# A change to a kernel

A Trainium2 kernel in raw Bass. Each change is traced through the code before it is run; then its result is given, and at the end why.

## The inputs

From the reference program:

~~~python
D_MODEL = 1024
BATCH = 1
SEQ = 256
DEPTH = 1
POOL_WIDTH = D_MODEL // 2
POOL_GROUPS = 4
POOL_GROUP_DIM = POOL_WIDTH // POOL_GROUPS
POOL_WINDOWS = (2, 4, 8, 16)
N_HEADS = 8
HEAD_DIM = 64
ATTN_WIDTH = N_HEADS * HEAD_DIM
ROT_DIM = HEAD_DIM // 4
ROPE_THETA = 500000.0
IDX_HEADS = 8
IDX_DIM = 64
TOPK_MAX = 256
Q_BLOCK = 128
N_BRANCH = 2
D_FF = 2816
CONV_WIDTH = 3
EPS = 1e-6
IN_SPLITS = (POOL_WIDTH, ATTN_WIDTH, ATTN_WIDTH, ATTN_WIDTH,
             IDX_HEADS * IDX_DIM, IDX_DIM, IDX_HEADS, N_BRANCH * D_MODEL)
D_IN = POOL_WIDTH + 3 * ATTN_WIDTH + IDX_HEADS * IDX_DIM + IDX_DIM + IDX_HEADS + N_BRANCH * D_MODEL
DEPTH_2 = 2
CTX_LEN = 256
GRID_W = 64
N_HEADS_2 = D_MODEL // HEAD_DIM
CONV_CH = D_MODEL // 2
FOURIER_CH = D_MODEL // 2
FOURIER_GROUP = 64
WIN_ROWS = 8
WIN_COLS = 16
D_FF_2 = 4 * D_MODEL
N_MOD = 6
_drawn_inputs = setup_inputs
def setup_inputs(seed=0):
    out = dict(first_inputs(seed))
    for name, value in second_inputs(seed + 1).items():
        if name != "x":
            out[name + "_2"] = value
    return out
def setup_inputs(seed=0):
    import zlib
    import numpy as np
    out = dict(_drawn_inputs(seed))
    spreads = {}
    factors = {'conv_b': 3.897,
     'norm_mix_g_2': 5.655,
     'norm_mlp_g_2': 37.856,
     'na_q_g_2': 200.0,
     'na_k_g_2': 200.0,
     'na_rpb_2': 200.0,
     'ctx_2': 8.0,
     'c_ctx_2': 8.0,
     'na_w_qkv_2': 8.0,
     'na_w_out_2': 8.0}
    for name, (base, spread) in spreads.items():
        noise = np.random.default_rng([zlib.crc32(name.encode()), seed]).standard_normal(out[name].shape)
        drawn = base * np.exp(spread * noise) if base else spread * noise
        out[name] = __import__('jax').numpy.asarray(drawn.astype(out[name].dtype))
    for name, factor in factors.items():
        out[name] = (out[name] * factor).astype(out[name].dtype)
    return out
~~~

## The kernel

This version passes the check below. Parts that the changes do not touch are left out, as marked.

~~~python
import numpy as np
import concourse.bass as bass
from concourse import mybir
P = 128
D = 1024
EPS = 1e-6
BIG = -3.0e38
GONE = -3.4e38
DFF1 = 2816
IN_CHUNKS = 38
WEIGHTS = {
    "w_in": (8, IN_CHUNKS), "pool_w": (1, 4), "w_pool": (4, 8), "w_attn": (4, 8), "w_out": (8, 8),
    "w_up": (8, 44), "w_down": (22, 8),
    "ab_in": (8, 16), "ab_out": (8, 8), "na_in": (8, 24), "na_out": (8, 8),
    "w1_0a": (8, 16), "w1_0b": (8, 16), "w2_0a": (16, 8), "w2_0b": (16, 8), "w1_1": (8, 32), "w2_1": (32, 8),
# ... lines 16 to 28 left out
N_CONSTS = _columns(CONSTS, [
    ("ones", 128), ("ident", 128), ("perm", 128), ("rope_c", 256), ("rope_s", 256), ("causal", 128),
    ("rcnt", 64), ("blocks", 128)])
N_SEQS = _columns(SEQS, [("cs64", 256), ("c_seq", 512), ("s_seq", 512)])
# ... lines 33 to 42 stand in the diff
BANK_READ = {"w_in": "win", "pool_w": "mix_x", "w_pool": "yp", "w_attn": "ya", "w_out": "wout_r", "w_up": "up_conv",
             "w_down": "down_r", "ab_in": "ab", "ab_out": "about_r", "w1_0a": "r0a", "w2_0a": "d0a_r",
             "w1_0b": "r0b", "w2_0b": "d0b_r", "na_in": "na", "na_out": "nao_r", "w1_1": "r1", "w2_1": "d1_r"}
NRAW, NHI = 9, 4
def weight_plan():
    plan, n = [], 0
    for name in ORDER:
        for _ in range(ADA_BEFORE.get(name, 0)):
            plan.append(("ada", n))
            n += 1
        kt, nt = WEIGHTS[name]
        for u in range(-(-kt * nt // 8)):
            plan.append((name, u))
            first, upto = ADA_AFTER.get(name, (0, 0))
            if u > first and (u - first) % 2 and n < upto:
                plan += [("ada", n), ("ada", n + 1)]
# ... lines 59 to 61 left out
PLAN = weight_plan()
UNIT = {key: i for i, key in enumerate(PLAN)}
SPLIT = [i for i, (name, _) in enumerate(PLAN) if name != "ada"]
SPLIT_AT = {PLAN[i]: s for s, i in enumerate(SPLIT)}
# ... lines 66 to 80 left out
def before(name):
    return range(UNIT[name, 0] - ADA_BEFORE.get(name, 0), UNIT[name, 0])
def split_places():
    hi, lo, n_hi, n_lo = {}, {}, 1, 0
    for i, (name, _) in enumerate(PLAN):
        later = [s for s, at in enumerate(SPLIT) if at >= i][:3 if name == "ada" else 4]
        upto = min(later[-1] + 1 if later else len(SPLIT), sum(at < i + NRAW for at in SPLIT))
        hi[i] = range(n_hi, max(n_hi, upto))
        n_hi = max(n_hi, upto)
        ahead = max(n_hi - 1, sum(at <= i for at in SPLIT))
        lo[i] = range(n_lo, max(n_lo, ahead))
        n_lo = max(n_lo, ahead)
    return hi, lo
def mm_counts():
    unit_done, chunk_done, n = {}, {}, 0
    for i, (name, u) in enumerate(PLAN):
        if name == "ada":
# ... lines 98 to 106 left out
            if unit_end:
                unit_done[i] = n
# ... lines 109 to 114 stand in the diff
    return CHUNK_DONE[name, WEIGHTS[name][1] - 1]
IN_TURN = {
# ... lines 117 to 126 left out
    "square_sum": [("n0_sum", 1), ("n1_sum", 1), ("nc_sum", 1), ("nx_sum", 1), ("ng_sum", 1), ("m0_sum", 1), ("na_sum", 1),
# ... lines 128 to 140 left out
class Waits:
    def __init__(self, eng):
        self.eng, self.met = eng, {}
    def wait_ge(self, signal, n):
        n += signal.base
        if n > self.met.get(signal.stem, 0):
            self.eng.wait_ge(signal.sem, n)
            self.met[signal.stem] = n
class Signal:
    def __init__(self, stem, sem, base=0):
        self.stem, self.sem, self.base, self.n = stem, sem, base, 0
# ... lines 152 to 154 left out
class Signals:
    def __init__(self, nc):
        self.nc, self.made = nc, {}
        for stem, turns in IN_TURN.items():
            sem, base = nc.alloc_semaphore("s_" + stem), 0
# ... lines 160 to 173 left out
def launch_program(nc, dram, out):
# ... lines 175 to 178 left out
    MUL, ADD, SUB, MAXOP, MINOP = ALU.mult, ALU.add, ALU.subtract, ALU.max, ALU.min
    S = Signals(nc)
# ... lines 181 to 187 left out
    raw = [sb(f"raw{i}", 1024) for i in range(NRAW)]
    wlo = [sb(f"wlo{i}", 1024, f32r, at=base + 4096 * i) for i in range(NRAW)]
    whi = [sb(f"whi{i}", 1024, f32r) for i in range(NHI)]
    R = sb("R", 8 * 512).rearrange("p (c t) -> p c t", c=8)
# ... lines 192 to 200 left out
    ada = sb("ada", 2 * 96).rearrange("p (l v c) -> p l v c", l=2, v=2)
# ... lines 202 to 207 left out
    sq = [sb(f"sq{i}", 512) for i in range(2)]
# ... lines 209 to 212 left out
    ssum = sb("ssum", 512)
# ... lines 214 to 217 left out
    ps = [nc.alloc_psum_tensor(f"ps{i}", [P, 512], f32)[:, :] for i in range(8)]
# ... lines 219 to 221 left out
    def const(name, i=0, n=None):
        at, m = CONSTS[name]
        n = m if n is None else n
        return con[:, at + i:at + i + n]
# ... lines 226 to 230 left out
    LEFT, RIGHT, WHOLE = slice(0, 256), slice(256, 512), slice(0, 512)
    def plain(ap):
        return ap.bitcast(f32)
# ... lines 234 to 301 left out
    def sync_program(e):
        w = Waits(e)
        def load(i):
            name, u = PLAN[i]
            cols = dram[name].shape[2]
            if i >= NRAW:
                w.wait_ge(S("mm"), UNIT_DONE[i - NRAW])
# ... lines 309 to 311 left out
            e.dma_start(raw[i % NRAW][:, :cols], dram[name][u]).then_inc(S(f"load{i % NRAW}").sem, 16)
        def load_bias(h):
            w.wait_ge(S("mm"), end_of("w2_0b"))
# ... lines 315 to 342 left out
    def tensor_program(e):
        w = Waits(e)
        bank6 = [None]
        def linear(name, T, acts, hi_ready, lo_ready, first=None, during=None, following=None, midway=None,
# ... lines 347 to 349 left out
            for n in range(begin, nt):
                T_, acts_, hi_, lo_ = first if n < early else (T, acts, hi_ready, lo_ready)
# ... lines 352 to 354 left out
                if g >= 3:
                    signal, count = bank_left(*CHUNKS[g - 3])
                    w.wait_ge(S(signal), count)
                for k in range(kt):
                    blk = n * kt + k
                    s = SPLIT_AT[name, blk // 8]
                    c = blk % 8 * 128
                    w_hi = whi[s % NHI][:, c:c + 128]
                    w_lo = wlo[SPLIT[s] % NRAW][:, c:c + 128]
                    ah, al = acts_(k)
                    ah, al = ah[:, :Tn], al[:, :Tn]
                    last = k == kt - 1
                    end = blk % 8 == 7
                    w.wait_ge(S("whi"), s + 1)
# ... lines 369 to 375 stand in the diff
                                lo_(x)
                                m = e.matmul(o, whi[s % NHI][:, 128 * x:128 * x + 128], acts_(x)[1][:, :Tn],
                                             start=False, stop=x == 7)
                            m.then_inc(S("mm").sem, 1)
# ... lines 380 to 386 stand in the diff
                    if last and during:
                        during(n)
                    if midway and k == kt // 2 - 1:
# ... lines 390 to 395 stand in the diff
            return wait
        def ready_low(v_signal, p_signal, per):
# ... lines 398 to 406 left out
        def ada_unit(i):
            iu = UNIT["ada", i]
            l, quad, k, pair = i // 48, i // 16 % 3, i // 2 % 8, i % 2
            slot = iu % NRAW
            w.wait_ge(S(f"load{slot}"), 16 * (iu // NRAW + 1))
# ... lines 412 to 414 left out
            for j in range(2):
                q = 32 * (2 * pair + j)
                m = e.matmul(ps[7][q:q + 32, :], cond[:, k, :], raw[slot][:, 512 * j:512 * j + 512],
                             start=k == 0, stop=k == 7)
            m.then_inc(S("mm").sem, 1)
        def ada_following(name, u):
            i = UNIT[name, u] + 1
# ... lines 422 to 429 stand in the diff
            w.wait_ge(S("ada_copy"), quad + 1)
            free6()
# ... lines 432 to 435 left out
        def written(name, n):
            if (name, n) in ADA_WRITTEN:
                ada_turned(ADA_WRITTEN[name, n])
        def row_sum(bank, total, last, part_signal, part, square_signal, square, done):
            w.wait_ge(S(part_signal), part)
# ... lines 441 to 456 stand in the diff
                m = e.matmul(ps[5][:, k], const("ones"), ssum[:, k], start=True, stop=True)
            m.then_inc(S(st + "_row").sem, 1)
        w.wait_ge(S("ones"), 16)
        for h in range(2):
            w.wait_ge(S("squares"), h + 1)
            for c in range(4):
                m = e.matmul(ps[4][:, :256], const("ones"), squares[h][:, 256 * c:256 * c + 256],
                             start=h == 0 and c == 0, stop=h == 1 and c == 3)
        m.then_inc(S("n0_sum").sem, 1)
        def index_heads(b, first):
            nk = 128 * (b + 1)
            for h in range(first, first + 4):
# ... lines 469 to 503 left out
        def during_in(n):
            m = n - 1
            if m in ROPE:
# ... lines 507 to 510 left out
                e.matmul(ps[6][:, :256], const("perm"), tmp[j % 2][:, :256], start=True, stop=True).then_inc(S("rope_mm").sem, 1)
# ... lines 512 to 526 left out
            written("w_in", n)
        def after_in(u):
# ... lines 529 to 533 left out
            ada_following("w_in", u)
        linear("w_in", 256, lambda k: (Ahi[:, k], Alo[:, k]), ready("n0_hi"), ready("n0_lo"), during=during_in,
               following=after_in, first=(256, lambda k: (E_hi[:, k], E_lo[:, k]), ready("e0_hi"), ready("e0_lo")))
        s = SPLIT_AT["pool_w", 0]
        w_hi, w_lo = whi[s % NHI], wlo[SPLIT[s] % NRAW]
        for n in range(4):
            g = CHUNK_AT["pool_w", n]
            o = ps[g % 3][:, :256]
            signal, count = bank_left(*CHUNKS[g - 3])
            w.wait_ge(S(signal), count)
            w.wait_ge(S("whi"), s + 1)
            w.wait_ge(S("B_hi"), n + 1)
# ... lines 546 to 552 stand in the diff
        linear("w_out", 256, lambda k: (Ahi[:, k], Alo[:, k]), ready("Z_hi"), ready("Z_lo"),
               following=lambda u: ada_following("w_out", u))
        def during_up(n):
            if n == 0:
                row_sum(ps[4][:, :256], ssum[:, :256], sq[1][:, :256], "n1_part", 6, "n1_sq", 8, "n1_sum")
            written("w_up", n)
        linear("w_up", 256, lambda k: (Ahi[:, k], Alo[:, k]), ready("n1_hi"), ready("n1_lo"), during=during_up,
               following=lambda u: ada_following("w_up", u),
               first=(256, lambda k: (E_hi[:, k], E_lo[:, k]), ready("e1_hi"), ready("e1_lo")))
# ... lines 562 to 564 left out
        linear("w_down", 256, lambda k: Hc(k, 256), ready("H_hi"), ready("H_lo"), following=after_down)
        row_sum(ps[5][:, :256], ssum[:, :256], sq[0][:, :256], "nx_part", 6, "nx_sq", 8, "nx_sum")
        w.wait_ge(S("nc_v"), 1)
        row_sum(ps[4][:, :256], ssum_g, sq[1][:, :256], "ng_part", 6, "ng_sq", 8, "ng_sum")
# ... lines 569 to 589 left out
        ada_before("ab_in")
        linear("ab_in", 512, lambda k: (Ahi[:, k], Alo[:, k]), n2_hi, n2_lo, during=during_ab,
               following=lambda u: ada_following("ab_in", u))
# ... lines 593 to 604 left out
        def C_lo(k):
            w.wait_ge(S("C_lo" if k < 4 else "D_lo"), k % 4 + 1)
# ... lines 607 to 622 stand in the diff
                w.wait_ge(S("na_bank"), b - 1)
            else:
                w.wait_ge(S("na_t"), 16)
            return ps[4 + b % 2]
        def head_sum(j, src, T, n):
            w.wait_ge(S("na"), n + 1)
            o = turn_bank("norm", j)[:, :T]
            e.matmul(o, const("blocks"), src, start=True, stop=True).then_inc(S("hn_sum").sem, 1)
# ... lines 631 to 661 left out
        def during_na(n):
            m = n - 1
            if 0 <= m < 24:
# ... lines 665 to 667 left out
                else:
                    w.wait_ge(S("na"), m + 1)
# ... lines 670 to 674 left out
            written("na_in", n)
# ... lines 676 to 683 left out
        linear("na_in", lambda n: 256 if NA_CHUNKS[n][0] == "q" else 512, lambda k: (Ahi[:, k], Alo[:, k]), ready("na_hi", 2),
               ready_low("na_lo", "na_lp", 2), during=during_na, midway=lambda n: after_na(n - 1))
        def out_part(n, pairs):
            g, s = CHUNK_AT["na_out", n], SPLIT_AT["na_out", n]
            o = ps[g % 3][:, :256]
# ... lines 689 to 695 stand in the diff
                w.wait_ge(S("O2_hi"), k + 1)
                e.matmul(o, w_hi, Ohi[:, k], start=k == 0, stop=False)
# ... lines 698 to 700 left out
                if k == 7:
                    m.then_inc(S("mm").sem, 1)
# ... lines 703 to 723 left out
        linear("w1_1", 256, lambda k: (Ahi[:, k], Alo[:, k]), ready("m1_hi"), ready("m1_lo"), during=during_1,
               first=(258, lambda k: (Ehi[:, k], Elo[:, k]), e2_hi, e2_lo))
        linear("w2_1", 256, lambda k: Hc(k, 256), ready("h1_hi"), ready("h1_lo"))
    def scalar_program(e):
        w = Waits(e)
        def hi(s):
            i = SPLIT[s]
            cols = dram[PLAN[i][0]].shape[2]
            w.wait_ge(S(f"load{i % NRAW}"), 16 * (i // NRAW + 1))
            if s >= NHI:
                w.wait_ge(S("mm"), UNIT_DONE[SPLIT[s - NHI]])
            e.activation(whi[s % NHI][:, :cols], raw[i % NRAW][:, :cols], ACT.Copy).then_inc(S("whi").sem, 1)
        def his(i):
            for s in HI_AT[i]:
                hi(s)
        def product(name, n):
            w.wait_ge(S("mm"), CHUNK_DONE[name, n])
# ... lines 741 to 743 left out
        def square(st, src, into, scale=None):
            kw = {} if scale is None else {"scale": scale}
            e.activation(into, src, ACT.Square, **kw).then_inc(S(st + "_sq").sem, 1)
# ... lines 747 to 752 left out
        def shifted_hi(st, c, x, cols, layer, which, count):
            for i, q in enumerate(range(cols.start // 256, cols.stop // 256)):
                w.wait_ge(S(st + "_t"), count + i + 1)
                e.activation(Ahi[:, c, half(q)], x[:, half(i)], ACT.Identity,
                             bias=ada[:, layer, q, 24 * which + c:24 * which + c + 1]).then_inc(S(st + "_hi").sem, 1)
        e.dma_start(const("ones"), dram["consts"][:, 0:128]).then_inc(S("ones").sem, 16)
# ... lines 759 to 790 left out
        for what, i in walk("w_in"):
# ... lines 792 to 836 left out
        w.wait_ge(S("mm"), end_of("w_in"))
# ... lines 838 to 840 left out
        for what, i in walk("pool_w"):
# ... lines 842 to 848 left out
        w.wait_ge(S("mm"), end_of("pool_w"))
# ... lines 850 to 856 left out
        w.wait_ge(S("mm"), end_of("w_attn"))
# ... lines 858 to 867 left out
        for what, i in walk("w_out"):
# ... lines 869 to 892 left out
        for what, i in walk("w_up"):
# ... lines 894 to 926 left out
        def square_down(c):
            w.wait_ge(S("down_r"), c + 1)
            if c >= 2:
                w.wait_ge(S("nx_part"), c - 1)
                w.wait_ge(S("ng_part"), c - 1)
            square("nx", R[:, c, LEFT], ssum[:, :256] if c == 0 else sq[0][:, :256])
            square("ng", R[:, c, LEFT], ssum_g if c == 0 else sq[1][:, :256], param("g_fin", c))
        nc_x = [tmp[i] for i in range(5)]
        def context_step(u):
# ... lines 936 to 942 left out
            if 7 <= u <= 14:
                c = u - 7
                w.wait_ge(S("nc_t"), c + 1)
                e.activation(Ahi[:, c, RIGHT], nc_x[c % 5][:, :256], ACT.Identity,
                             bias=ada[:, 0, 1, c:c + 1]).then_inc(S("nc_hi").sem, 1)
# ... lines 948 to 955 stand in the diff
        square_down(7)
        w.wait_ge(S("ng_v"), 1)
        e.activation(X[0][:, 0:256], X[0][:, 0:256], ACT.Sqrt).then_inc(S("ng_r").sem, 1)
# ... lines 959 to 968 stand in the diff
            if what == "ada":
                his(i)
            if what == "chunk":
                c = i % 4
                if i < 8:
                    e.activation((F if i < 4 else AX_)[:, c], product("ab_in", i), ACT.Copy).then_inc(S("ab").sem, 1)
# ... lines 975 to 979 left out
        w.wait_ge(S("mm"), end_of("ab_in"))
# ... lines 981 to 986 left out
        def square_whole(st, made, c):
            w.wait_ge(S(made), 2 * c + 2)
            if c >= 3:
                w.wait_ge(S(st + "_part"), c - 2)
            square(st, R[:, c], ssum if c == 0 else sq[c % 2])
# ... lines 992 to 998 stand in the diff
                    square_whole("m0", "about_r", i - 1)
                if i == 6:
                    e.preload_act_table(ACT.Sqrt)
                if i == 7:
# ... lines 1003 to 1008 stand in the diff
            kw = {} if bias is None else {"bias": bias}
            e.activation(m, o, ACT.Relu, **kw).then_inc(S(r).sem, 1)
        def hidden_hi(st, n, T):
            w.wait_ge(S(st + "_sq"), n + 1)
            e.activation(Hc(n, T)[0], tmp[n % 5][:, :T], ACT.Copy).then_inc(S(st + "_hi").sem, 1)
        for x in "ab":
            name, down = "w1_0" + x, "w2_0" + x
            for i in before(name):
                his(i)
            for what, i in walk(name):
                if what == "unit":
                    his(UNIT[name, i])
                if what == "ada":
                    his(i)
                if what == "chunk":
                    if i:
                        if x == "b" and i == 1:
                            w.wait_ge(S("mm"), end_of("w2_0a"))
# ... lines 1027 to 1032 left out
            for what, i in walk(down):
                if what == "unit":
                    his(UNIT[down, i])
                if what == "chunk" and x == "b":
                    if i:
                        square_whole("na", "d0b_r", i - 1)
                    if i == 6:
                        e.preload_act_table(ACT.Sqrt)
        square_whole("na", "d0b_r", 7)
        e.preload_act_table_set("natural_log_exp_and_others")
        w.wait_ge(S("na_v"), 1)
# ... lines 1044 to 1050 stand in the diff
            w.wait_ge(S("na_bank"), turn2["norm", j] + 1)
            if j >= 2:
# ... lines 1053 to 1072 left out
        def after_na(u):
            turned, scores, values = attend2(u)
            if values is not None:
                out2_hi(values)
            if turned:
# ... lines 1078 to 1085 stand in the diff
                his(UNIT["na_in", i])
            if what == "chunk":
# ... lines 1088 to 1092 left out
                o = product("na_in", n)
                if norm2(n):
                    j, dst, T = norm2(n)
                    sqr = sq[j % 2]
# ... lines 1097 to 1101 left out
                    e.activation(sqr[:, :T], o[:, :T], ACT.Square).then_inc(S("na").sem, 1)
                else:
                    if c:
                        w.wait_ge(S("v2_tr"), c)
                    e.activation(tmp[4], o, ACT.Copy).then_inc(S("na").sem, 1)
# ... lines 1107 to 1111 left out
        w.wait_ge(S("mm"), end_of("na_in"))
        w.wait_ge(S("pv2"), 8)
        for x in (256, 257):
            e.activation(Ehi[:, :, x], ada[:, 1, 0, 24:32], ACT.Copy).then_inc(S("e2_shift").sem, 1)
# ... lines 1116 to 1122 left out
        for what, i in walk("na_out"):
# ... lines 1124 to 1134 left out
        def shifted_m1(c):
            w.wait_ge(S("m1_t"), c + 1)
            e.activation(Ahi[:, c, LEFT], m1_x[c % 3][:, :256], ACT.Identity,
                         bias=ada[:, 1, 0, 24 + c:25 + c]).then_inc(S("m1_hi").sem, 1)
        for what, i in walk("w1_1"):
            if what == "unit":
                his(UNIT["w1_1", i])
            if what == "chunk":
# ... lines 1143 to 1157 left out
                else:
                    if n >= 5:
                        w.wait_ge(S("h1_lo"), n - 4)
                    relu_up("r1", product("w1_1", n)[:, :256], tmp[n % 5][:, :256])
        hidden_hi("h1", 31, 256)
        for what, i in walk("w2_1"):
            if what == "unit":
                his(UNIT["w2_1", i])
    def vector_program(e):
        w = Waits(e)
        own = S("v_step")
        def lo(s):
            i = SPLIT[s]
            cols = dram[PLAN[i][0]].shape[2]
            w.wait_ge(S("whi"), s + 1)
            e.tensor_tensor(wlo[i % NRAW][:, :cols], raw[i % NRAW][:, :cols], plain(whi[s % NHI][:, :cols]),
# ... lines 1174 to 1180 stand in the diff
        def early_lo(st, hi, into, c, cols, gain):
            w.wait_ge(S(st + "_hi"), c + 1)
            e.scalar_tensor_tensor(into[:, c, :256], R[:, c, cols], gain, plain(hi[:, c, :256]), MUL, SUB).then_inc(S(st + "_lo").sem, 1)
        def mean_inverse(st, r, total):
            w.wait_ge(S(st + "_sum"), 1)
            e.tensor_scalar(r, total, 1.0 / D, EPS, MUL, ADD).then_inc(own.sem, own.up())
# ... lines 1187 to 1193 left out
        def normed_lo(st, c, x, gain):
            w.wait_ge(S(st + "_t"), c + 1)
            w.wait_ge(S(st + "_hi"), c + 1)
            e.scalar_tensor_tensor(Alo[:, c, LEFT], x, gain, plain(Ahi[:, c, LEFT]), MUL, SUB).then_inc(S(st + "_lo").sem, 1)
        def rescaled(st, name, n, r, T=256):
# ... lines 1199 to 1201 left out
        def ada_copied(quad):
            w.wait_ge(S("mm"), UNIT_DONE[UNIT["ada", 16 * quad + 15]])
# ... lines 1204 to 1222 left out
        def ada_place(i):
            los(i)
            if PLAN[i][1] % 16 == 15:
                ada_copied(PLAN[i][1] // 16)
# ... lines 1227 to 1229 left out
        for h in range(2):
            w.wait_ge(S(f"x{h}"), 16)
            src = R[:, 4 * h:4 * h + 4, LEFT]
            e.tensor_tensor(squares[h].rearrange("p (c t) -> p c t", c=4), src, src, MUL).then_inc(S("squares").sem, 1)
# ... lines 1234 to 1250 left out
        def index_largest(b, first):
# ... lines 1252 to 1254 left out
            if first == 0:
                w.wait_ge(S("idx_acc"), 8 * b + 8)
                w.wait_ge(S("con"), 16)
                e.tensor_tensor(score[:, b, diag], score[:, b, diag], const("causal"), ADD).then_inc(own.sem, own.up())
# ... lines 1259 to 1263 left out
        def index_mask(b):
# ... lines 1265 to 1269 left out
            e.tensor_tensor(mask[:, b, diag], mask[:, b, diag], const("causal"), MINOP).then_inc(S("mask").sem, 1)
# ... lines 1271 to 1302 left out
        for what, i in walk("w_in"):
            if what == "unit":
                los(UNIT["w_in", i])
            if what == "chunk":
# ... lines 1307 to 1321 left out
                if m in ROPE:
# ... lines 1323 to 1327 left out
                    e.tensor_tensor(tmp[2 + j % 2][:, :256], ps[6][:, :256], const("rope_s"), MUL).then_inc(S("rope_s").sem, 1)
# ... lines 1329 to 1346 left out
        for what, i in walk("w_pool"):
# ... lines 1348 to 1354 left out
        for what, i in walk("w_attn"):
# ... lines 1356 to 1364 left out
        for c in range(8):
            w.wait_ge(S("Z_hi"), c + 1)
            w.wait_ge(S("z2"), c + 1)
            e.scalar_tensor_tensor(Alo[:, c, LEFT], z2[:, c], 0.5, plain(Ahi[:, c, LEFT]), MUL, SUB).then_inc(S("Z_lo").sem, 1)
        for what, i in walk("w_out"):
# ... lines 1370 to 1388 left out
        for what, i in walk("w_up"):
# ... lines 1390 to 1414 left out
        def context_lo(c):
            w.wait_ge(S("nc_hi"), c + 1)
            w.wait_ge(S("nc_t"), c + 1)
            e.scalar_tensor_tensor(Alo[:, c, RIGHT], nc_x[c % 5][:, :256], ada[:, 0, 1, c:c + 1], plain(Ahi[:, c, RIGHT]),
                                   ADD, SUB).then_inc(S("nc_lo").sem, 1)
# ... lines 1420 to 1434 left out
        for what, i in walk("w_down"):
# ... lines 1436 to 1453 left out
        def n2_lo(c):
            w.wait_ge(S("n2_hi"), c + 1)
            w.wait_ge(S("n2_t"), c + 1)
            e.scalar_tensor_tensor(Alo[:, c, LEFT], tmp[c % 5][:, :256], ada[:, 0, 0, c:c + 1], plain(Ahi[:, c, LEFT]),
                                   ADD, SUB).then_inc(S("n2_lo").sem, 1)
        for c in range(8):
# ... lines 1460 to 1462 left out
            e.scalar_tensor_tensor(tmp[c % 5][:, :256], R[:, c, LEFT], GF[:, c:c + 1], r12, MUL, MUL).then_inc(S("n2_t").sem, 1)
            if c >= 4:
# ... lines 1465 to 1477 stand in the diff
            if what == "chunk":
                n, c = i, i % 4
# ... lines 1480 to 1484 left out
                written("ab_in", n)
                if 8 <= n < 12:
                    w.wait_ge(S("ab"), n - 3)
                    e.tensor_tensor(Zc[:, c], product("ab_in", n), AX_[:, c], MUL).then_inc(S("ab_v").sem, 1)
# ... lines 1489 to 1495 left out
                if n >= 12:
                    w.wait_ge(own, own.n)
                    e.tensor_tensor(cv[:, c], product("ab_in", n), cv[:, c], MUL).then_inc(S("ab_v").sem, 1)
            if what == "ada":
                ada_place(i)
# ... lines 1501 to 1506 left out
        def gated(name, made, layer, which, n, T, dest):
            o = product(name, n)
            for q in range(T // 256):
                gate = ada[:, layer, q, 24 * which + 16 + n:24 * which + 17 + n]
                e.scalar_tensor_tensor(R[:, n, half(q)], o[:, half(q)], gate, R[:, n, half(q)], MUL, ADD).then_inc(S(made).sem, 1)
        w.wait_ge(S("xout"), 8)
        for what, i in walk("ab_out"):
            if what == "unit":
# ... lines 1515 to 1521 stand in the diff
            m = column[:, 0:4]
# ... lines 1523 to 1526 left out
        def spread(st, r_signal, count):
            for j in range(4):
                k = slice(128 * j, 128 * j + 128)
                w.wait_ge(S(r_signal), count)
                e.tensor_scalar(ssum[:, k], ident, column[:, 4 + j:5 + j], None, MUL, ALU.bypass).then_inc(S(st + "_diag").sem, 1)
        def shifted_lo(st, c, x, layer, which):
            if c in (1, 3, 5):
                return
            for q in range(2):
                w.wait_ge(S(st + "_hi"), 2 * c + q + 1)
                w.wait_ge(S(st + "_t"), 2 * c + q + 1)
                e.scalar_tensor_tensor(Alo[:, c, half(q)], x[:, half(q)], ada[:, layer, q, 24 * which + c:24 * which + c + 1],
                                       plain(Ahi[:, c, half(q)]), ADD, SUB).then_inc(S(st + "_lo").sem, 1)
# ... lines 1540 to 1552 left out
                if c >= 4:
                    shifted_lo(st, c - 4, tmp[(c - 4) % 5], layer, which)
# ... lines 1555 to 1560 stand in the diff
        for x in "ab":
            name, down = "w1_0" + x, "w2_0" + x
            for i in before(name):
                ada_place(i)
            for what, i in walk(name):
                if what == "unit":
                    los(UNIT[name, i])
                if what == "chunk":
                    written(name, i)
                if what == "ada":
                    ada_place(i)
            for what, i in walk(down):
                if what == "unit":
                    los(UNIT[down, i])
                if what == "chunk":
                    gated(down, f"d0{x}_r", 0, 1, i, 512, None)
        column_mean("na")
# ... lines 1578 to 1583 left out
            w.wait_ge(own, own.n)
        e.tensor_scalar(m, m, -0.5, 1.5, MUL, ADD).then_inc(own.sem, own.up())
# ... lines 1586 to 1594 stand in the diff
            if j >= 2:
                w.wait_ge(S("hn_rr"), j - 1)
# ... lines 1597 to 1659 left out
        for what, i in walk("na_in"):
# ... lines 1661 to 1671 left out
        for x in (256, 257):
            w.wait_ge(S("e2_shift"), x - 255)
            e.tensor_tensor(Elo[:, :, x], ada[:, 1, 0, 24:32], plain(Ehi[:, :, x]), SUB).then_inc(S("e2_shift_lo").sem, 1)
        w.wait_ge(S("gain2"), 4)
        for what, i in walk("na_out"):
# ... lines 1677 to 1686 left out
        def m1_lo(c):
            w.wait_ge(S("m1_hi"), c + 1)
            w.wait_ge(S("m1_t"), c + 1)
            e.scalar_tensor_tensor(Alo[:, c, LEFT], m1_x[c % 3][:, :256], ada[:, 1, 0, 24 + c:25 + c], plain(Ahi[:, c, LEFT]),
                                   ADD, SUB).then_inc(S("m1_lo").sem, 1)
# ... lines 1692 to 1701 left out
        for what, i in walk("w1_1"):
            if what == "unit":
                los(UNIT["w1_1", i])
            if what == "chunk":
# ... lines 1706 to 1708 left out
                if n < 3:
                    o = product("w1_1", n)
# ... lines 1711 to 1713 left out
                    rescaled("m1", "w1_1", n, rst[:, LEFT])
                    m1_steps(*((0, 4), (4, 10), (0, 0))[n])
        for what, i in walk("w2_1"):
            if what == "unit":
                los(UNIT["w2_1", i])
            if what == "chunk":
                gated("w2_1", "d1_r", 1, 1, i, 256, None)
    def gpsimd_program(e):
        w = Waits(e)
# ... lines 1723 to 1728 stand in the diff
        def part(st, total, x, c):
            w.wait_ge(S(st + "_sq"), c + 1)
            if c > 1:
# ... lines 1732 to 1737 stand in the diff
        def pool_group(n):
            width = 2 << n
            w.wait_ge(S("win"), n + 1)
            src, step, j = upad[:, n], 1, 0
            while step < width:
                dst = ptmp[:, j]
                w.wait_ge(own, own.n)
                e.tensor_tensor(dst[:, 16:272], src[:, 16:272], src[:, 16 - step:272 - step], ADD).then_inc(own.sem, own.up())
                src, step, j = dst, step * 2, 1 - j
            w.wait_ge(own, own.n)
            e.tensor_scalar(pooled[:, n], src[:, 16:272], 1.0 / width, 1.0, MUL, MUL).then_inc(own.sem, own.up())
            w.wait_ge(own, own.n)
            w.wait_ge(S("con"), 16)
            e.tensor_tensor(pooled[:, n, 0:16], src[:, 16:32], const("rcnt", 16 * n, 16), MUL).then_inc(own.sem, own.up())
            w.wait_ge(own, own.n)
            e.tensor_tensor(pooled[:, n], pooled[:, n], upad[:, n, 16:272], SUB).then_inc(S("pooled").sem, 1)
# ... lines 1754 to 1763 left out
        for what, i in walk("w_in"):
            if what == "chunk":
                n, m = i, i - 1
                if m in ROPE:
# ... lines 1768 to 1772 left out
                    e.tensor_tensor(x, x, const("rope_c"), MUL).then_inc(own.sem, own.up())
# ... lines 1774 to 1787 left out
            minus_hi("mix_lo", Alo[:, 4 + n, LEFT], tmp[n][:, :256], Ahi[:, 4 + n, LEFT])
        for g in range(4):
# ... lines 1790 to 1795 stand in the diff
            w.wait_ge(S("up_conv"), 2 * c + 2)
            e.tensor_tensor(b, b, a, MUL).then_inc(S("up_ab").sem, 1)
            w.wait_ge(S("up_ab"), c + 1)
            w.wait_ge(S("H_hi"), c + 1)
            hi, lo = Hc(c, 256)
            minus_hi("H_lo", lo, b, hi)
        parts("nc", ssum_c, lambda c: X[0][:, half(c % 2)])
        for c in range(1, 7):
            part("nx", ssum[:, :256], sq[0][:, :256], c)
            part("ng", ssum_g, sq[1][:, :256], c)
# ... lines 1806 to 1811 left out
        parts("m0", ssum, lambda c: sq[c % 2])
        def shifted_lo(st, layer, which):
            for c in (1, 3, 5):
                for q in range(2):
                    x = tmp[c % 5][:, half(q)]
                    w.wait_ge(S(st + "_hi"), 2 * c + q + 1)
                    e.tensor_tensor(x, x, plain(Ahi[:, c, half(q)]), SUB).then_inc(own.sem, own.up())
# ... lines 1819 to 1821 left out
        def hidden(st, nt, T, ramp):
            for n in range(nt + 1):
# ... lines 1824 to 1826 left out
                if n < nt:
                    x = tmp[n % 5][:, :T]
                    w.wait_ge(S(ramp), n + 1)
                    e.tensor_tensor(x, x, x, MUL).then_inc(S(st + "_sq").sem, 1)
# ... lines 1831 to 1861 left out
        for what, i in walk("na_in"):
            if what == "chunk" and norm2(i - 1):
                j, _, T = norm2(i - 1)
                head_newton(j, T)
            if what == "after":
                after_na(i)
# ... lines 1868 to 1873 stand in the diff
        def _(eng):
            sync_program(eng)
# ... lines 1876 to 1948 left out
def kernel(**inputs):
# ... lines 1950 to 1952 left out
    w_in = a["w_in"][0]
    cuts = np.cumsum([512, 512, 512, 512, 512, 64, 8])
    pool, q, k, v, iq, ik, iw, gates = np.split(w_in, cuts, axis=1)
    w_in = np.concatenate([pool, iq, ik, ik, iw, np.zeros((D, 120), np.float32), q, k, v, gates], axis=1)
# ... lines 1957 to 1996 left out
~~~

## The check

Each version is built for the chip and then run in the instruction-level simulator with its race detector on. The run must end, and the outputs must be finite and agree with the reference within bounds. A version can fail by a data race, a semaphore race, a deadlock, NaN or inf, wrong values, a read of memory that it has not written, or a refusal by the build. The simulator fills memory that was never written with NaN and refuses most reads of bytes that still belong to an earlier tile.

## Change 1, to the kernel above

~~~diff
--- before.py
+++ after.py
@@ -33,10 +33,10 @@
 ORDER = ["w_in", "pool_w", "w_pool", "w_attn", "w_out", "w_up", "w_down", "ab_in", "ab_out", "w1_0a", "w2_0a",
          "w1_0b", "w2_0b", "na_in", "na_out", "w1_1", "w2_1"]
 ADA_STEPS = 96
-ADA_BEFORE = {"ab_in": 4, "w1_0a": 6, "na_in": 6}
-ADA_AFTER = {"w_in": (16, 48), "w_out": (0, 48), "w_up": (0, 48), "ab_in": (0, 90), "ab_out": (2, 90),
-             "w1_0a": (0, 90)}
-ADA_WRITTEN = {("w_in", 34): 0, ("w_up", 4): 1, ("w_up", 20): 2, ("ab_in", 14): 3, ("w1_0a", 2): 4, ("na_in", 2): 5}
+ADA_BEFORE = {"ab_in": 6, "w1_0a": 6, "na_in": 8}
+ADA_AFTER = {"w_in": (16, 48), "w_out": (0, 48), "w_up": (2, 48), "ab_in": (0, 88), "ab_out": (4, 88),
+             "w1_0a": (0, 88)}
+ADA_WRITTEN = {("w_in", 34): 0, ("w_up", 6): 1, ("w_up", 22): 2, ("ab_in", 14): 3, ("w1_0a", 2): 4, ("na_in", 2): 5}
 EARLY = {"w_in": 3, "w_up": 4, "w1_1": 3}
 NA_CHUNKS = [(x[0], int(x[1])) for x in ("k0 q0 v0 k1 q1 k2 q2 v1 k3 q3 k4 q4 v2 k5 q5 v3 k6 q6 v4 k7 q7 v5 v6 v7").split()]
 NA_AT = {key: n for n, key in enumerate(NA_CHUNKS)}
@@ -109,6 +109,10 @@
     return unit_done, chunk_done
 UNIT_DONE, CHUNK_DONE = mm_counts()
 HI_AT, LO_AT = split_places()
+LOW_BY_POOL = [SPLIT_AT[key] for key in (("w_in", 2), ("w_in", 3), ("w_up", 2), ("w_up", 3), ("w1_1", 2), ("w1_1", 3),
+                                         ("w1_1", 4))]
+LOW = {s: ("wlo_p", LOW_BY_POOL.index(s) + 1) if s in LOW_BY_POOL else ("wlo", s + 1 - sum(p < s for p in LOW_BY_POOL))
+       for s in range(len(SPLIT))}
 CHUNKS = [(name, n) for name in ORDER for n in range(WEIGHTS[name][1])]
 CHUNK_AT = {key: g for g, key in enumerate(CHUNKS)}
 def end_of(name):
@@ -369,7 +373,7 @@
                     hi_(k)
                     e.matmul(o, w_hi, ah, start=k == 0, stop=False)
                     if kt == 8 and n == early:
-                        w.wait_ge(S("wlo"), s + 1)
+                        low_ready(s)
                         e.matmul(o, w_lo, ah, start=False, stop=False)
                         if last:
                             for x in range(8):
@@ -380,7 +384,7 @@
                     else:
                         lo_(k)
                         e.matmul(o, w_hi, al, start=False, stop=False)
-                        w.wait_ge(S("wlo"), s + 1)
+                        low_ready(s)
                         m = e.matmul(o, w_lo, ah, start=False, stop=last)
                         if last or end:
                             m.then_inc(S("mm").sem, 1)
@@ -390,6 +394,9 @@
                         midway(n)
                     if end and following:
                         following(blk // 8)
+        def low_ready(s):
+            signal, count = LOW[s]
+            w.wait_ge(S(signal), count)
         def ready(signal, per=1, base=0):
             def wait(k):
                 w.wait_ge(S(signal), base + per * (k + 1))
@@ -422,8 +429,8 @@
             while PLAN[i][0] == "ada" and i not in before(next_stage(name)):
                 ada_unit(PLAN[i][1])
                 i += 1
-        def ada_before(name):
-            for i in before(name):
+        def ada_before(name, first=0, upto=None):
+            for i in before(name)[first:upto]:
                 ada_unit(PLAN[i][1])
         def ada_turned(quad):
             ada_small = tmp[5]
@@ -441,16 +448,13 @@
             e.matmul(bank, const("ones"), total, start=True, stop=False)
             w.wait_ge(S(square_signal), square)
             e.matmul(bank, const("ones"), last, start=False, stop=True).then_inc(S(done).sem, 1)
-        def column_sums(st, last):
-            for j in range(8):
-                src = ssum if j < 4 else last
-                if j == 0:
-                    w.wait_ge(S(st + "_part"), 6)
-                if j == 4:
-                    w.wait_ge(S(st + "_sq"), 8)
-                k = slice(128 * (j % 4), 128 * (j % 4) + 128)
-                m = e.matmul(ps[4][:, j:j + 1], src[:, k], const("ones", 0, 1), start=True, stop=True)
-            m.then_inc(S(st + "_sum").sem, 1)
+        def column_sums(st, total, columns, signal, count):
+            w.wait_ge(S(st + signal), count)
+            for j in range(4):
+                m = e.matmul(ps[4][:, columns + j:columns + j + 1], total[:, 128 * j:128 * j + 128], const("ones", 0, 1),
+                             start=True, stop=True)
+            return m
+        def column_rows(st):
             for j in range(4):
                 k = slice(128 * j, 128 * j + 128)
                 w.wait_ge(S(st + "_diag"), j + 1)
@@ -546,7 +550,7 @@
             e.matmul(o, w_hi[:, 128 * n:128 * n + 128], Ahi[:, n, :256], start=True, stop=False)
             w.wait_ge(S("B_lo"), n + 1)
             e.matmul(o, w_hi[:, 128 * n:128 * n + 128], Alo[:, n, :256], start=False, stop=False)
-            w.wait_ge(S("wlo"), s + 1)
+            low_ready(s)
             e.matmul(o, w_lo[:, 128 * n:128 * n + 128], Ahi[:, n, :256], start=False, stop=True).then_inc(S("mm").sem, 1)
         linear("w_pool", 256, lambda k: (Ahi[:, 4 + k], Alo[:, 4 + k]), ready("mix_hi"), ready("mix_lo"))
         linear("w_attn", 256, lambda k: (Ahi[:, k], Alo[:, k]), ready("O_hi"), ready("O_lo"))
@@ -607,16 +611,24 @@
         linear("ab_out", 512, lambda k: (Ahi[:, k], Alo[:, k]), C_hi, C_lo,
                following=lambda u: ada_following("ab_out", u))
         w.wait_ge(S("D_x"), 4)
-        column_sums("m0", sq[1])
-        ada_before("w1_0a")
+        column_sums("m0", ssum, 0, "_part", 6)
+        column_sums("m0", sq[1], 4, "_sq", 8).then_inc(S("m0_sum").sem, 1)
+        ada_before("w1_0a", 0, 4)
+        column_rows("m0")
+        ada_before("w1_0a", 4)
         linear("w1_0a", 512, lambda k: (Ahi[:, k], Alo[:, k]), ready("m0_hi", 2), ready_low("m0_lo", "m0_lp", 2),
                during=lambda n: written("w1_0a", n), following=lambda u: ada_following("w1_0a", u))
         linear("w2_0a", 512, lambda k: Hc(k, 512), ready("h0a_hi"), ready("h0a_lo"))
         linear("w1_0b", 512, lambda k: (Ahi[:, k], Alo[:, k]), ready("m0_hi", 2), ready_low("m0_lo", "m0_lp", 2))
         linear("w2_0b", 512, lambda k: Hc(k, 512), ready("h0b_hi"), ready("h0b_lo"))
         w.wait_ge(S("m0_t"), 16)
-        column_sums("na", sq[1])
-        ada_before("na_in")
+        ada_before("na_in", 0, 2)
+        column_sums("na", ssum, 0, "_part", 6)
+        ada_before("na_in", 2, 4)
+        column_sums("na", sq[1], 4, "_sq", 8).then_inc(S("na_sum").sem, 1)
+        ada_before("na_in", 4, 6)
+        column_rows("na")
+        ada_before("na_in", 6)
         def turn_bank(what, j):
             b = turn2[what, j]
             if b >= 2:
@@ -689,7 +701,7 @@
             signal, count = bank_left(*CHUNKS[g - 3])
             w.wait_ge(S(signal), count)
             w.wait_ge(S("whi"), s + 1)
-            w.wait_ge(S("wlo"), s + 1)
+            low_ready(s)
             for k in pairs:
                 w_hi = whi[s % NHI][:, 128 * k:128 * k + 128]
                 w_lo = wlo[SPLIT[s] % NRAW][:, 128 * k:128 * k + 128]
@@ -948,8 +960,11 @@
         w.wait_ge(S("ctx"), 16)
         for what, i in walk("w_down"):
             if what == "unit":
-                his(UNIT["w_down", i])
-            if what == "chunk" and i:
+                if i == 20:
+                    square_down(6)
+                if i < 21:
+                    his(UNIT["w_down", i])
+            if what == "chunk" and 0 < i < 7:
                 square_down(i - 1)
             if what == "after":
                 context_step(i)
@@ -959,10 +974,11 @@
         for c in range(8):
             w.wait_ge(S("n2_t"), c + 1)
             e.activation(Ahi[:, c, LEFT], tmp[c % 5][:, :256], ACT.Identity, bias=ada[:, 0, 0, c:c + 1]).then_inc(S("n2_hi").sem, 1)
+        his(UNIT["w_down", 21])
+        for i in before("ab_in"):
+            his(i)
         w.wait_ge(S("nx_v"), 1)
         e.activation(ssum[:, :256], rst[:, LEFT], ACT.Sqrt).then_inc(S("nx_r").sem, 1)
-        for i in before("ab_in"):
-            his(i)
         for what, i in walk("ab_in"):
             if what == "unit":
                 his(UNIT["ab_in", i])
@@ -992,7 +1008,7 @@
         for what, i in walk("ab_out"):
             if what == "unit":
                 his(UNIT["ab_out", i])
-            if what == "ada":
+            if what == "ada" and i < UNIT["ab_out", 7]:
                 his(i)
             if what == "chunk":
                 if i:
@@ -1003,6 +1019,8 @@
                     square_whole("m0", "about_r", 7)
         w.wait_ge(S("m0_v"), 1)
         e.activation(column[:, 4:8], column[:, 0:4], ACT.Sqrt).then_inc(S("m0_r").sem, 1)
+        for i in range(UNIT["ab_out", 7] + 1, before("w1_0a")[0]):
+            his(i)
         for c in range(8):
             shifted_hi("m0", c, tmp[c % 5], WHOLE, 0, 1, 2 * c)
         def relu_up(r, o, m, bias=None):
@@ -1044,7 +1062,11 @@
         e.activation(column[:, 4:8], column[:, 0:4], ACT.Ln).then_inc(S("na_ln").sem, 1)
         w.wait_ge(S("na_ln"), 1)
         e.activation(column[:, 4:8], column[:, 4:8], ACT.Exp, scale=-0.5).then_inc(S("na_r").sem, 1)
+        w.wait_ge(S("mm"), end_of("w2_0b"))
+        his(before("na_in")[0])
         for c in range(8):
+            if c == 4:
+                his(before("na_in")[1])
             shifted_hi("na", c, tmp[c % 5], WHOLE, 1, 0, 2 * c)
         def head_root(j, T):
             m, r = tmp[j % 2][:, :T], tmp[2 + j % 2][:, :T]
@@ -1078,8 +1100,7 @@
                 turned2(*turned)
             if scores:
                 exp2(*scores)
-        w.wait_ge(S("mm"), end_of("w2_0b"))
-        for i in before("na_in"):
+        for i in before("na_in")[2:]:
             his(i)
         for what, i in walk("na_in"):
             if what == "unit":
@@ -1174,7 +1195,8 @@
                             SUB).then_inc(S("wlo").sem, 1)
         def los(i):
             for s in LO_AT[i]:
-                lo(s)
+                if s not in LOW_BY_POOL:
+                    lo(s)
         def product(name, n):
             w.wait_ge(S("mm"), CHUNK_DONE[name, n])
             return ps[CHUNK_AT[name, n] % 3]
@@ -1465,13 +1487,13 @@
                 n2_lo(c - 4)
         for c in range(4, 8):
             n2_lo(c)
+        for i in before("ab_in"):
+            ada_place(i)
         e.reciprocal(r1, r1).then_inc(S("nx_v").sem, 1)
         def final_norm(c):
             w.wait_ge(S("nx_r"), 1)
             w.wait_ge(S("n2_lo"), 8)
             e.scalar_tensor_tensor(R[:, c, LEFT], R[:, c, LEFT], param("g_fin", c), ssum[:, :256], MUL, MUL).then_inc(S("xout").sem, 1)
-        for i in before("ab_in"):
-            ada_place(i)
         for what, i in walk("ab_in"):
             if what == "unit":
                 los(UNIT["ab_in", i])
@@ -1515,7 +1537,7 @@
                 los(UNIT["ab_out", i])
             if what == "chunk":
                 gated("ab_out", "about_r", 0, 0, i, 512, None)
-            if what == "ada":
+            if what == "ada" and i < UNIT["ab_out", 7]:
                 ada_place(i)
         def column_mean(st):
             w.wait_ge(S(st + "_sum"), 1)
@@ -1555,6 +1577,8 @@
         column_mean("m0")
         e.reciprocal(column[:, 0:4], column[:, 0:4]).then_inc(S("m0_v").sem, 1)
         spread("m0", "m0_r", 1)
+        for i in range(UNIT["ab_out", 7] + 1, before("w1_0a")[0]):
+            ada_place(i)
         w.wait_ge(S("about_r"), 16)
         w.wait_ge(S("gain2"), 2)
         norm_whole("m0", 0, 1)
@@ -1586,9 +1610,11 @@
         w.wait_ge(own, own.n)
         e.tensor_tensor(r, r, m, MUL).then_inc(S("na_rr").sem, 1)
         spread("na", "na_rr", 1)
+        for i in before("na_in")[:2]:
+            ada_place(i)
         w.wait_ge(S("d0b_r"), 16)
         norm_whole("na", 1, 0)
-        for i in before("na_in"):
+        for i in before("na_in")[2:]:
             ada_place(i)
         def head_mean(j, T):
             w.wait_ge(S("hn_sum"), j + 1)
@@ -1723,6 +1749,11 @@
         own = S("p_step")
         def minus_hi(done, into, x, hi):
             e.tensor_tensor(into, x, plain(hi), SUB).then_inc(S(done).sem, 1)
+        def low(name, u):
+            s = SPLIT_AT[name, u]
+            i = SPLIT[s]
+            w.wait_ge(S("whi"), s + 1)
+            e.tensor_tensor(wlo[i % NRAW], raw[i % NRAW], plain(whi[s % NHI]), SUB).then_inc(S("wlo_p").sem, 1)
         def parts(st, total, squares_of):
             for c in range(1, 7):
                 part(st, total, squares_of(c), c)
@@ -1732,6 +1763,8 @@
                 w.wait_ge(S(st + "_part"), c - 1)
             e.tensor_tensor(total, total, x, ADD).then_inc(S(st + "_part").sem, 1)
         e.memset(cond, 0.0).then_inc(S("cond0").sem, 1)
+        low("w_in", 2)
+        low("w_in", 3)
         w.wait_ge(S("win"), 1)
         e.memset(upad[:, :, 0:16], 0.0).then_inc(own.sem, own.up())
         e.memset(ptmp[:, :, 0:16], 0.0).then_inc(own.sem, own.up())
@@ -1790,6 +1823,8 @@
             w.wait_ge(S("O_hi"), g + 1)
             minus_hi("O_lo", Alo[:, g, LEFT], oT[:, g], Ahi[:, g, LEFT])
         parts("n1", ssum[:, :256], lambda c: sq[c % 2][:, :256])
+        low("w_up", 2)
+        low("w_up", 3)
         for c in range(22):
             a, b = tmp[2 * c % 4][:, :256], tmp[(2 * c + 1) % 4][:, :256]
             w.wait_ge(S("up_silu"), c + 1)
@@ -1868,6 +1903,8 @@
         for u in range(24, LAST2 + 1):
             after_na(u)
         parts("m1", ssum[:, :256], lambda c: sq[c % 2][:, :256])
+        for u in (2, 3, 4):
+            low("w1_1", u)
         hidden("h1", 32, 256, "r1")
     with nc.Block() as block:
         @block.sync
~~~

### Trace

1. The hunks, in order.
- Plan constants: ADA_BEFORE, ADA_AFTER and ADA_WRITTEN move ada units. This touches raw slots, `mm` counts and ps[7].
- `LOW_BY_POOL` and `LOW`: seven low halves move to Pool under a new signal `wlo_p`.
- Tensor: `low_ready` replaces four `wlo` waits; `ada_before` takes a slice; `column_sums` is split into sums (ps[4]) and `column_rows` (ps[5]); m0 and na sequences are reordered.
- Scalar: `square_down(6)` moves to unit 20; `his` of w_down 21, before(ab_in), the ab_out tail pair and before(na_in)[:2] move.
- Vector: `los` skips Pool's entries; the matching `ada_place` calls move, and the `nx_v` reciprocal comes later.
- Pool: `low` is called for w_in 2,3, w_up 2,3 and w1_1 2,3,4.

2. Ada counts. w_in u=17..37 odd is 11 pairs, so n=22. w_out u=1,3,5,7 gives 30. w_up from u=3 needs 9 pairs (u=3..19), giving 48. ab_in before 6 gives 54, then 8 pairs give 70. ab_out u=5,7 gives 74. w1_0a before 6 gives 80, then u=1,3,5,7 give 88. na_in before 8 gives 96, equal to ADA_STEPS.

3. Is each quad complete before it is written? Ada 31 follows w_up 3 and is turned at chunk 6; ada 47 follows w_up 19 and is turned at 22 (both margins three, as before: 1 to 4, 17 to 20). Ada 63 follows ab_in 9 and is turned at 14. Ada 79 ends before(w1_0a), turned at 2. Ada 95 ends before(na_in), turned at 2. `ada_turned` also waits `ada_copy` at quad+1. Timing and completeness hold.

4. `LOW` counts. With w_in at s=0.., s=0,1 want `wlo` 1,2; s=2,3 want `wlo_p` 1,2; s=4 wants `wlo` 4+1-2=3. Vector emits 0,1 from LO_AT[0]=range(0,3), skipping 2; its next `lo` is s=4 and makes 3. Pool calls in list order, so w_up 2 is `wlo_p` 3 and w1_1 4 is 7. Each count has one producer engine in order.

5. Pool operands. `wlo` lies at `base + 4096 * i`, with the same size and stride as the raw slots, and Vector's old form wrote it from the same raw slot. w_in, w_up and w1_1 have kt=8, hence 8 blocks of 128 and 1024 columns a unit, so the unsliced tiles are filled by the load. All operands are SBUF, and `minus_hi` already subtracts into f32r tiles on Pool. The Trainium skill's GPSIMD reference bars only PSUM and warns of reads across cores; this subtraction stays in each core's partitions and waits for ScalarE's `whi`.

6. Can whi or raw be overwritten under Pool? `hi(s)` waits `UNIT_DONE[SPLIT[s - NHI]]` and `load(i)` waits `UNIT_DONE[i - NRAW]`. The unit's last matmul comes after `low_ready(s)`, including the path `n == early` (w_in 3, w1_1 3), so either overwrite follows Pool's increment.

7. Does Pool block early? `low("w_in", 3)` needs whi 4. HI_AT[0]=range(1,4), issued on Scalar at unit 0, covers s=3; `hi(3)` needs only its load. `cond0` is signalled before. For w_up, the hi of 0..3 are all issued by unit 0, and `parts("n1")` needs squares made in `walk("w_out")`. For w1_1, `low(4)` needs hi(4), in HI_AT of unit 1, waiting for unit 0's matmuls; tensor unit 0 needs Vector's low, not Pool. `hidden("h1")` only starts later. The scalar body for w1_1 chunk 0 is partly left out; no printed line there waits on Pool's h1 work.

8. w_down, L = index of unit 21. Chunk 6 ends at block 153, unit 19, so `square_down(6)` at unit 20 waits `down_r` 7. Does Vector need Scalar's unit 20 first? LO_AT[19] reaches w_down 20 and LO_AT[20] is w_down 21, whose hi was issued by unit 18. Only LO_AT[21] (ab_in 0) needs Scalar's unit 20 hi, after chunk 6 in natural walk order; `walk` itself is left out. Squares run 0..5, 6, 7, each once, with part waits of c-1. No cycle shows.

9. Before ab_in. `his(w_down 21)` is ab_in 1 (L+8), load gated by UNIT_DONE[L-1]. HI_AT[L+3] is ab_in 2 (L+11), load gated by UNIT_DONE[L+2], the second ada. Tensor reaches `ada_before("ab_in")` after the nx and ng sums, which printed lines tie to earlier squares and `nc_v`, not to `nx_v`. Vector's LO_AT[L+3] is ab_in 1, whose hi Scalar issues after the n2 shifts; those need `n2_t`, all issued before `ada_place`. The reciprocal then follows. No ada 15 mod 16 is in 48..53, so `ada_copied` does not run there; r1 is untouched. Closed.

10. ab_out tail, U = unit 7. w1_0a 0 is at U+9, excluded at U by `at < i + NRAW`. HI_AT[U+1] is w1_0a 0, HI_AT[U+2] is w1_0a 1, loads gated by UNIT_DONE[U] and UNIT_DONE[U+1]. Tensor runs ada 72,73 in `ada_following("ab_out", 7)` before the sums. Vector's LO_AT[U+2] is w1_0a 0; Scalar issues that hi before `shifted_hi("m0")`. Both ranges stop before before(w1_0a)[0], so nothing is done twice.

11. m0 and na sums. The first four columns wait `_part` 6, the last four `_sq` 8, as before, and the final matmul signals `_sum`. Could starting columns 4..7 harm 0..3? By the Trainium skill's PSUM page a starting matmul clears bits over the bank, not data; each column is a complete one-matmul result. Vector overwrites ssum in `spread` only after `_sum`. `S("m0_t")` 16 still precedes the na writes to ps[4] and ps[5].

12. na, L = w2_0b's last. HI_AT[L+1] is na_in 0 (L+9) and HI_AT[L+2] is na_in 1, load gated by UNIT_DONE[L+1], ada 88, which Tensor runs before the na sums. Vector's `before("na_in")[:2]` gives LO_AT[L+2]= na_in 0, needing only Scalar's `his(before[0])`, placed ahead of `c == 0`. Had it needed `his(before[1])` at c == 4, a cycle with `na_t` would arise; it does not, since lo trails hi by one. [2:] gives na_in 1 next, and ada 95 keeps `ada_copied(5)`.

13. Tensor's ada order stays PLAN order under slices 0:2, 2:4, 4:6, 6: and 0:4, 4:, so `mm` counts remain right. `column_rows` waits `_diag`, from Vector, after `_sum`; no ada in between is owed to it except later ones, whose loads nobody needs before diag.

14. Ranking. No certain fault is found. The riskiest new access is Pool's in-place write of a raw slot, closed by `w.wait_ge(S("whi"), s + 1)` before and `low_ready(s)` after; the riskiest wait is Vector's na_in 0 low, closed by `his(before("na_in")[0])`. Left-out `walk` and signal allocation leave some doubt. The forecast is a pass.

Verdict before the run: it passes the check (chance of passing: 83 in 100).

### Result

The version passed the check. It also gave the right result on a Trainium2 chip.

## Why change 1 passed

A near version deadlocked:

~~~text
DeadlockException: Deadlock detected!
simulate(): machine quiescent with 12 timeline(s) still parked — deadlock:
  Core 0: PE waits for DVE, DVE waits for PE.
  Core 0: PE is stuck at I-11670 (EventSemaphore, just before kernel.py:709): s_wlo (Sem200) is 232 and must be >= 234. DVE I-15893 (TensorTensor, kernel.py:1194) would add 1, but comes 21 instructions after I-15856, where DVE is stuck; 65 more instructions would add to it.
  Core 0: DVE is stuck at I-15856 (TensorCopy, kernel.py:1634): s_v2_tr (Sem194) is 7 and must be >= 8. PE I-11705 (Matmult, kernel.py:684) would add 1, but comes 23 instructions after I-11670, where PE is stuck.
[cut]
~~~

From that version to this one:

~~~diff
--- before.py
+++ after.py
@@ -702,5 +702,5 @@
             w.wait_ge(S(signal), count)
             w.wait_ge(S("whi"), s + 1)
-            w.wait_ge(S("wlo"), s + 1)
+            low_ready(s)
             for k in pairs:
                 w_hi = whi[s % NHI][:, 128 * k:128 * k + 128]
~~~

The easiest place to break is a low-half wait that keeps the old count after some low halves have left Vector. The code's rule is that a count must be reachable from the increments that the signal's producing engine can make before it needs anything from behind the wait. `LOW` gives each split its signal and a count that skips Pool's entries, and `out_part` now uses it through `low_ready(s)`.

The units before `na_out` add up to 38+1+4+4+8+44+22+16+8+16+16+16+16+24 = 233, so its first split is s = 233. Four of Pool's seven low halves (two each of `w_in` and `w_up`) come earlier, which makes the right count 233+1-4 = 230.

The near version kept `w.wait_ge(S("wlo"), s + 1)`, hence 234, the number in its message. `s_wlo` stood at 232, enough for 230. PE parked at I-11670. DVE was stuck at I-15856, wanting `s_v2_tr` 8, which PE I-11705 adds 23 instructions later. DVE's next `wlo` increment, I-15893, lay behind that, so the cycle closed. With 230 PE passes that wait, and the run ended.

Pool's own writes are held by `w.wait_ge(S("whi"), s + 1)` before them. The tensor's `low_ready(s)` precedes the `mm` increment that frees the slots.

The trace in hindsight. The forecast was right. Step 4 decided it: `LOW` subtracts Pool's entries and each signal has one producer engine. It checked `w_in` and the last Pool counts but never worked out the `na_out` wait, 230 against 234. Step 1 only counted it among "four `wlo` waits", and step 14 named other places as the riskiest. Recounted, one detail is off: step 8 has `LO_AT[19]` reach `w_down` 20, but that low half is already in `LO_AT[18]` and the entry of unit 19 is empty. The conclusion of step 8 does not depend on it. Steps 7, 8 and 9 leaned partly on left-out lines (the `w1_1` chunk body, `walk`, the code around `nc_v`). The pass settles those doubts for the simulator, and the separate right result on the chip agrees.

To carry over. When some increments of a counted semaphore move to another engine, list every wait on the old semaphore, including those in helpers outside the main loop such as `out_part`, and recompute each count from the increments that remain. A count that is too high by a few can deadlock if its missing increments sit behind work that the waiter itself must release.
